# A change to a kernel

A Trainium2 kernel in raw Bass. Each change is traced through the code before it is run; then its result is given, and at the end why.

## The inputs

From the reference program:

~~~python
D_MODEL = 1024
BATCH = 1
SEQ = 256
DEPTH = 2
DEC_BATCH = 8
DEC_SEQ = 1
PAST_LEN = 2048
PAGE_SIZE = 128
D_MIX = D_MODEL
W_A = D_MIX // 2
RG_BLOCKS = 8
RG_BW = W_A // RG_BLOCKS
CONV_W = 4
RG_C = 8.0
W_B = D_MIX - W_A
HG_HEADS = 4
HG_DK = W_B // HG_HEADS
HG_DV = W_B // HG_HEADS
HK = HG_HEADS * HG_DK
HG_CHUNK = 64
D_IN = 2 * W_A + 2 * HK + 2 * W_B
D_FF = ((8 * D_MODEL // 3 + 255) // 256) * 256
N_EXPERTS = 8
TOP_K = 2
N_DENSE = (DEPTH + 1) // 2
N_MOE = DEPTH // 2
EPS = 1e-6
kernel_name = "hymba_style_rglru_hgrn2_moe_adaln_decode"
F32 = jnp.float32
_drawn_inputs = setup_inputs
def setup_inputs(seed: int = 0) -> dict:
    key = jax.random.key(seed)
    ks = iter(jax.random.split(key, 40))
    def nrm(shape, scale=1.0):
        return jax.random.normal(next(ks), shape, F32) * scale
    u = jax.random.uniform(next(ks), (DEPTH, W_A), F32, minval=0.9, maxval=0.999)
    s = u ** (1.0 / RG_C)
    rg_lambda = jnp.log(s) - jnp.log1p(-s)
    return {
        "x_prompt": nrm((BATCH, SEQ, D_MODEL)),
        "x_sample": nrm((DEC_BATCH, DEC_SEQ, D_MODEL)),
        "c_prompt": nrm((BATCH, D_MODEL)),
        "c_sample": nrm((DEC_BATCH, D_MODEL)),
        "state_rglru_h": nrm((DEPTH, DEC_BATCH, W_A)),
        "state_rglru_conv": nrm((DEPTH, DEC_BATCH, CONV_W - 1, W_A)),
        "state_hgrn": nrm((DEPTH, DEC_BATCH, HG_HEADS, HG_DK, HG_DV), 0.5),
        "mod_w": nrm((DEPTH, D_MODEL, 6 * D_MODEL), 0.5 * D_MODEL ** -0.5),
        "mod_b": nrm((DEPTH, 6 * D_MODEL), 0.02),
        "norm1_g": 1.0 + nrm((DEPTH, D_MODEL), 0.02),
        "norm2_g": 1.0 + nrm((DEPTH, D_MODEL), 0.02),
        "w_in": nrm((DEPTH, D_MODEL, D_IN), D_MODEL ** -0.5),
        "conv_w": nrm((DEPTH, CONV_W, W_A), CONV_W ** -0.5),
        "conv_b": nrm((DEPTH, W_A), 0.02),
        "rg_wa": nrm((DEPTH, RG_BLOCKS, RG_BW, RG_BW), RG_BW ** -0.5),
        "rg_ba": nrm((DEPTH, W_A), 0.02),
        "rg_wx": nrm((DEPTH, RG_BLOCKS, RG_BW, RG_BW), RG_BW ** -0.5),
        "rg_bx": nrm((DEPTH, W_A), 0.02),
        "rg_lambda": rg_lambda,
        "rg_out_g": 1.0 + nrm((DEPTH, W_A), 0.02),
        "hg_lb_logits": nrm((DEPTH, HK), 0.1),
        "hg_norm_g": 1.0 + nrm((DEPTH, W_B), 0.02),
        "w_out": nrm((DEPTH, D_MIX, D_MODEL), D_MIX ** -0.5),
        "ffn_w1": nrm((N_DENSE, D_MODEL, D_FF), D_MODEL ** -0.5),
        "ffn_w3": nrm((N_DENSE, D_MODEL, D_FF), D_MODEL ** -0.5),
        "ffn_w2": nrm((N_DENSE, D_FF, D_MODEL), D_FF ** -0.5),
        "router_w": nrm((N_MOE, D_MODEL, N_EXPERTS), D_MODEL ** -0.5),
        "moe_w1": nrm((N_MOE, N_EXPERTS, D_MODEL, D_FF), D_MODEL ** -0.5),
        "moe_w3": nrm((N_MOE, N_EXPERTS, D_MODEL, D_FF), D_MODEL ** -0.5),
        "moe_w2": nrm((N_MOE, N_EXPERTS, D_FF, D_MODEL), D_FF ** -0.5),
        "final_g": 1.0 + nrm((D_MODEL,), 0.02),
    }
def setup_inputs(seed=0):
    import zlib
    import numpy as np
    out = dict(_drawn_inputs(seed))
    spreads = {}
    factors = {'norm1_g': 2.754,
     'norm2_g': 4.389,
     'rg_ba': 8.0,
     'rg_bx': 6.847,
     'rg_out_g': 23.43,
     'hg_norm_g': 8.0,
     'final_g': 7.749}
    for name, (base, spread) in spreads.items():
        noise = np.random.default_rng([zlib.crc32(name.encode()), seed]).standard_normal(out[name].shape)
        drawn = base * np.exp(spread * noise) if base else spread * noise
        out[name] = __import__('jax').numpy.asarray(drawn.astype(out[name].dtype))
    for name, factor in factors.items():
        out[name] = (out[name] * factor).astype(out[name].dtype)
    return out
~~~

## The kernel

This version passes the check below. Parts that the changes do not touch are left out, as marked.

~~~python
import concourse.bass as bass
from concourse import mybir
from contextlib import ExitStack
D = 1024
T = 256
NS = 8
N = T + NS
P = 128
KC = D // P
L = 2
WA = 512
AC = WA // P
H = 4
U = 3072 // P
F = 2816
FC = F // P
NE = 8
CW = 4
EPS = 1e-6
COND = 1 + NS
LOT = 128
MAXLOTS = NE + 2 * N // (LOT + 1)
G = F // 256
R = 9
SLAB = 2048
LEVELS = 8
def trunk(nc, a, o):
# ... lines 28 to 30 left out
    ALU = mybir.AluOpType
    ACT = mybir.ActivationFunctionType
    AX = mybir.AxisListType
    ctx = ExitStack()
    with ctx:
        def sb(name, shape, dt=fp32):
            return ctx.enter_context(nc.sbuf_tensor(name, shape, dt))
        def sem(name):
            return ctx.enter_context(nc.semaphore(name))
        ring = sb("ring", [P, R, SLAB])
        xT = sb("xT", [P, KC, N])
        hT = sb("hT", [P, KC, N])
        par = sb("par", [P, 5 * P])
        modT = sb("modT", [P, L, 6 * KC, COND])
        uT = sb("uT", [P, U * N])
        mixed = nc.sbuf_base
        yT = sb("yT", [P, KC, N])
        AT = sb("AT", [P, 2, H, P])
        ATx = sb("ATx", [P, H, P])
        vtok = sb("vtok", [P, 2, H, P])
        S = sb("S", [P, NS * H, P])
        oT = sb("oT", [P, H, N])
        bT = sb("bT", [P, H, T])
        xaP = sb("xaP", [P, AC, CW - 1 + T])
        gw = sb("gw", [P, 2, AC, P])
        mixed_end = nc.sbuf_base
        short = nc.sbuf_base
        ar = sb("ar", [P, 7 * H * N])
# ... lines 59 to 62 left out
        before = sb("before", [P, P])
# ... lines 64 to 79 left out
        f32r = mybir.dt.float32r
        def split_at(name, n, offset, words):
            return [[nc.alloc_sbuf_tensor_at(f"{name}_{part}{i}", [P, words], f32r,
                                             offset=offset + 4 * words * (2 * i + x))
                     for i in range(n)] for x, part in enumerate(("hi", "lo"))]
        assert 6 * 4 * SLAB <= mixed_end - mixed
        wH, wL = split_at("slab", 3, mixed, SLAB)
        (hH,), (hL,) = split_at("tokens", 1, short + 4 * 4608, 1024)
        aH, aL = split_at("act", 2, short, 256)
        ps = [ctx.enter_context(nc.psum_tensor(f"ps{i}", [P, 512], fp32)) for i in range(8)]
        u = uT[:, :].rearrange("p (c n) -> p c n", n=N)
        XA, GA, QB, FB, IB, GB = (u[:, 4 * i:4 * i + 4, :] for i in range(6))
        prow = uT[:, 0:5 * P].rearrange("p (t c) -> p t c", c=P)
        xrow = uT[:, 1024:1024 + 3 * D].rearrange("p (t c) -> p t c", c=D)
        modrow = hT[0:COND, :, :].rearrange("p c n -> p (c n)")[:, 0:512].rearrange("p (i n) -> p i n", i=2)
        yrow = xrow
        act = uT[:, 0:FC * N].rearrange("p (c n) -> p c n", n=N)
        h2tok = uT[:, 0:3 * D].rearrange("p (t c) -> p t c", c=D)
        acc = uT[:, 3 * D:3 * D + KC * N].rearrange("p (c n) -> p c n", n=N)
        rt = uT[:, 5184:5184 + 24 * 3 * NE].rearrange("p (n t e) -> p n t e", t=3, e=NE)
        W4 = H * N
        def lot(i):
            return ar[:, i * W4:(i + 1) * W4].rearrange("p (h n) -> p h n", n=N)
        xc, rg, ig, ag, mu, gt, g2 = (lot(i) for i in range(7))
        LD = [ar[:, 1024 * i:1024 * (i + 1)] for i in range(2)]
        LW = [ar[:, 2048 + 1024 * i:3072 + 1024 * i] for i in range(2)]
# ... lines 106 to 113 left out
        gat = ar[:, 3456:3840].rearrange("p (t j) -> p t j", j=LOT)
        gatT = ar[:, 3840:3840 + N]
        stmp = ar[:, 4224:4608].rearrange("p (t j) -> p t j", j=LOT)
        fsg = [ar[:, 4608 + N * i:4608 + N * (i + 1)] for i in range(2)]
        sfin = ar[:, 5120:5632]
        MODB, G1, G2 = 0, 96, 112
        CWW, CB, BA, BX, LAM, OG, LBL, HG, FG, CP = 128, 160, 168, 176, 184, 192, 200, 208, 216, 224
        CS, SH, SCV = 256, 320, 384
        class Stream:
            def __init__(self):
                self.pos = self.n = 0
                self.loads = [0] * R
                self.user = [None] * R
            def take(self):
                s = self.pos % R
                before_, self.user[s] = self.user[s], self.n
                self.pos += 1
                self.n += 1
                self.loads[s] += 1
                return s, self.loads[s], before_
            def align(self):
                self.pos += -self.pos % R
        IT = 4 * R
        LS = 3 * G
        def mod_rows(n):
            return ps[0 if n < MOD_DONE[0] and n % 2 else 7][0:COND, 0:256]
        def mod_columns(n, count=1):
            o_ = 2 * COND * (n - max(x for x in (0,) + MOD_DONE if x <= n))
            return ps[6][:, o_:o_ + 2 * COND * count].rearrange("p (c b) -> p c b", b=COND)
        full = [sem(f"slot_full{i}") for i in range(R)]
        used = sem("slab_used")
# ... lines 145 to 148 left out
        s_S = sem("sample_state_loaded")
# ... lines 150 to 163 left out
        s_h = sem("h_ready")
# ... lines 165 to 201 left out
        s_osp = sem("o_sample_psum")
# ... lines 203 to 209 left out
        s_oc = sem("vector_outputs")
        s_ocp = sem("vector_outputs_transposed")
        s_or = sem("vector_output_rows")
        s_fp = sem("ffn_up_psum")
        s_fs = sem("ffn_silu")
        s_fa = sem("ffn_act")
        s_fd = sem("ffn_down_psum")
        s_fx = sem("ffn_down_used")
        s_lg = sem("logits_psum")
        s_lgc = sem("logits_used")
# ... lines 220 to 245 left out
        s_ft = sem("final_transposed")
        s_fr = sem("final_rows")
        s_out = sem("outputs_stored")
        c_dve = sem("dve_chain")
        c_lot = sem("choice_step")
        c_act = sem("act_chain")
        c_pool = sem("pool_chain")
        outs = [0]
        class Chain:
            def __init__(self, eng, s, base=0):
                self.eng, self.s, self.n, self.base = eng, s, 0, base
            def __call__(self, ins):
                self.n += 1
                ins.then_inc(self.s, 1)
                self.eng.wait_ge(self.s, self.base + self.n)
        def wide(x, n):
            return x.unsqueeze(len(x.shape)).broadcast_to(list(x.shape) + [n])
        def slots(eng, i):
            def at(t):
                s = t % R
                per = len(range(s, LS, R))
                eng.wait_ge(full[s], i * (16 * per) + 16 * (LOADS[s] + t // R + 1))
                return ring[:, s, :]
            return at
        block = ctx.enter_context(nc.Block())
        @block.sync
        def _(sp):
            st = Stream()
            def load(src, base_used=None):
                s, _, prev = st.take()
                if prev is not None:
                    sp.wait_ge(used, prev + 1)
                w = src.shape[1] * src.shape[2]
                dst = ring[:, s, 0:w].rearrange("p (k n) -> p k n", k=src.shape[1])
                sp.dma_start(dst, src).then_inc(full[s], 16)
            def projections(n0, n1):
                for n in range(n0, n1):
                    l, g = divmod(n, MG)
                    load(a["mod_w"][l].rearrange("(k p) n -> p k n", p=P)[:, :, g * 256:(g + 1) * 256])
# ... lines 285 to 337 left out
        def _(pool):
# ... lines 339 to 352 left out
                      allow_small_or_imprecise_dtypes=True))
            ch(g.iota(ar[:, 0:P].bitcast(i32), pattern=[[1, P]], base=0, channel_multiplier=0))
            ch(g.iota(ar[:, P:2 * P].bitcast(i32), pattern=[[0, P]], base=0, channel_multiplier=1))
            ch(g.memset(AT[:], 0.0))
            g.memset(xaP[:, :, 0:CW - 1], 0.0).then_inc(s_cst, 1)
            for l in range(L):
                pool.wait_ge(s_S, 16 * (l + 1))
                pool.wait_ge(s_f, l + 1)
                fb = FB[:, :, T:N].rearrange("p h b -> p b h")
# ... lines 362 to 366 left out
        def _(pe):
            st = Stream()
            mm = nc.tensor.matmul
            def slab():
                s, n, _ = st.take()
                pe.wait_ge(full[s], 16 * n)
                return ring[:, s, :]
            pe.wait_ge(s_cst, 1)
# ... lines 375 to 390 left out
            def turn_rows():
                n = mods[1]
                pe.wait_ge(s_mev, n + 1)
                if n in MOD_DONE:
                    pe.wait_ge(s_mod, MOD_DONE.index(n) + 1)
                for c in range(2):
                    last = nc.tensor.transpose(mod_columns(n)[:, c, :], modrow[:, n % 2, c * P:(c + 1) * P],
                                               ident[0:COND, 0:COND])
                last.then_inc(s_mtr, 1)
                mods[1] += 1
# ... lines 401 to 415 left out
            def mean_square(n, l):
                pe.wait_ge(s_sq, n)
                for k in range(KC):
                    last = mm(ps[0][:, 0:N], mean[D][:], yT[:, k, :], start=(k == 0), stop=(k == KC - 1))
                last.then_inc(s_ms, 1)
            def layer(l):
# ... lines 422 to 510 left out
                for b in range(NS):
                    for h in range(H):
                        c = h * NS + b
                        last = mm(ps[4][:, c:c + 1], S[:, b * H + h, :], QB[:, h, T + b:T + b + 1],
                                  start=True, stop=True)
                last.then_inc(s_osp, 1)
                project(FILL[l][3])
                pe.wait_ge(s_os, l + 1)
# ... lines 519 to 525 left out
                for g in range(4):
                    w = slab()[:, 0:2048].rearrange("p (k n) -> p k n", k=KC)
                    for m in range(2):
# ... lines 529 to 534 left out
                        if m == 0:
                            last.then_inc(s_wp, 1)
                    last.then_inc(used, 1)
                pe.wait_ge(s_oc, l + 1)
                nc.tensor.transpose(ps[4][0:80, 0:P], outc[:, :], ident[:]).then_inc(s_ocp, 1)
                mean_square(2 * l + 2, l)
                pe.wait_ge(s_h, 2 * l + 2)
            def dense():
                for g in range(G):
                    w1 = slab()[:, 0:2048].rearrange("p (k n) -> p k n", k=KC)
                    w3 = slab()[:, 0:2048].rearrange("p (k n) -> p k n", k=KC)
                    for m in range(2):
                        c = 2 * g + m
                        if c >= 3:
                            pe.wait_ge(s_fa, c - 2)
                        for x, w in enumerate((w1, w3)):
                            for k in range(KC):
                                last = mm(ps[c % 3 * 2 + x][:, 0:N], w[:, k, m * P:(m + 1) * P], hT[:, k, :],
                                          start=(k == 0), stop=(k == KC - 1))
                            if m == 0 and x == 1:
                                last.then_inc(s_fp, 1)
                            elif m == 1:
                                last.then_inc(used, 1)
                pe.wait_ge(s_fa, FC)
                for q in range(4):
                    if q >= 2:
                        pe.wait_ge(s_fx, 2 * q - 2)
                    for i, (k0, k1) in enumerate(DOWN):
                        w = slab()[:, 0:(k1 - k0) * 256].rearrange("p (k n) -> p k n", k=k1 - k0)
                        for m in range(2):
                            for k in range(k0, k1):
                                last = mm(ps[q % 2 * 2 + m][:, 0:N], w[:, k - k0, m * P:(m + 1) * P],
                                          act[:, k, :], start=(k == 0), stop=(k == FC - 1))
                            if i == 2 and m == 0:
                                last.then_inc(s_fd, 1)
                        last.then_inc(used, 1)
            def route():
                rows = (P, P, NS)
                pe.wait_ge(s_rtr, 16)
                for t in range(3):
                    for k in range(KC):
                        last = mm(ps[1][0:rows[t], t * NE:(t + 1) * NE], hT[:, k, t * P:t * P + rows[t]],
                                  rtr[:, k, :], start=(k == 0), stop=(k == KC - 1))
                last.then_inc(s_lg, 1)
                for t in range(3):
                    for q in range(2):
                        n = 2 * t + q
                        if n >= 2:
                            pe.wait_ge(s_htk, n - 1)
                        for c in range(4):
                            last = nc.tensor.transpose(ps[2 + n % 2][0:rows[t], c * P:(c + 1) * P],
                                                       hT[:, 4 * q + c, t * P:t * P + rows[t]], ident[:])
                        last.then_inc(s_htp, 1)
                pe.wait_ge(s_msk, 1)
                m = rt[:, 2]
                for t in range(3):
                    o_ = ps[0][0:rows[t], t * NE:(t + 1) * NE]
                    for s in range(t):
                        mm(o_, ones[:, 0:rows[t]], m[:, s, :], start=(s == 0), stop=False)
                    mm(o_, before[0:rows[t], 0:rows[t]], m[0:rows[t], t, :], start=(t == 0), stop=True)
                for t in range(3):
                    last = mm(ps[0][:, 3 * NE:4 * NE], ones[0:rows[t], :], m[0:rows[t], t, :],
                              start=(t == 0), stop=(t == 2))
                last.then_inc(s_rk, 1)
            def gather(n, q):
                pe.wait_ge(s_sel, n + 1)
                for c in range(4 * q, 4 * q + 4):
                    for t in range(3):
                        last = mm(ps[7][:, c % 4 * P:c % 4 * P + P],
                                  h2tok[0:ROWS[t], t, c * P:(c + 1) * P], sel[0:ROWS[t], t, :],
                                  start=(t == 0), stop=(t == 2))
                last.then_inc(s_gth, 1)
            def turn_gates():
                for t in range(3):
                    last = nc.tensor.transpose(ps[7][:, t * P:t * P + ROWS[t]], gat[0:ROWS[t], t, :],
                                               ident[0:ROWS[t], 0:ROWS[t]])
                last.then_inc(s_gTp, 1)
            def products(out, x, xl, w, wl, start, stop):
                mm(out, x, w, start=start, stop=False)
                mm(out, x, wl, start=False, stop=False)
                return mm(out, xl, w, start=False, stop=stop)
            def moe():
                pe.wait_ge(s_tab, 1)
                lots = pe.value_load(tab[0:1, 0:1], min_val=NE, max_val=MAXLOTS)
# ... lines 619 to 699 left out
        def _(act_):
            A = nc.scalar.activation
            ch = Chain(act_, c_act)
            def rows(name, tile, r0, src, n):
                act_.dma_start(prow[r0:r0 + n, tile, :], src).then_inc(s_row, 16)
            def flat(x, names):
                return x.rearrange(names, p=P)
# ... lines 707 to 729 left out
            def gate_weights(l):
                for x, name in enumerate(("rg_wa", "rg_wx")):
                    for half in range(2):
                        src = a[name][l].rearrange("(c two) i j -> two i c j", two=2)[half]
                        act_.dma_start(gw[64 * half:64 * half + 64, x, :, 64 * half:64 * half + 64], src)\
                            .then_inc(s_gw, 16)
# ... lines 736 to 751 left out
            def mod_row(count):
                for n in range(rowed[0], rowed[0] + count):
                    act_.wait_ge(used, MOD_SLAB[n] + 1)
                    A(modrow[:, n % 2, :], mod_rows(n), ACT.Copy).then_inc(s_mev, 1)
                rowed[0] += count
            mod_row(MOD_DONE[0])
            def rsqrt(out, in_):
                ch(A(out, in_, ACT.Ln, bias=eps[:, 0:1]))
                return A(out, out, ACT.Exp, scale=-0.5)
            def norm(n):
                if n == 0:
                    act_.wait_ge(s_xT, KC)
                else:
                    act_.wait_ge(s_x, n)
                A(yT[:, :, :], xT[:, :, :], ACT.Square).then_inc(s_sq, 1)
            def layer(l):
# ... lines 768 to 834 left out
                ch(A(keT[:, 0], ps[4][:, :].rearrange("p (h e) -> p h e", h=H), ACT.Copy))
                A(keT[:, 1], ps[5][:, :].rearrange("p (h e) -> p h e", h=H), ACT.Copy).then_inc(s_keT, 1)
                act_.wait_ge(s_op, l + 1)
                ch(A(oT[:, 0:2, 0:T], ps[0][:, :].rearrange("p (h t) -> p h t", h=2), ACT.Copy))
# ... lines 839 to 841 left out
                act_.wait_ge(s_kp, l + 1)
                A(sfin, ps[5][:, :], ACT.Copy).then_inc(s_sfs, 1)
                act_.wait_ge(s_sfs, l + 1)
                act_.dma_start(o["new_S_prompt"][l, 0].rearrange("h d e -> d h e"),
                               sfin.rearrange("p (h e) -> p h e", h=H)).then_inc(s_out, 16)
                outs[0] += 1
                mod_row(sum(fill[2]))
                act_.wait_ge(s_osp, l + 1)
                ch(A(oT[:, :, T:N], ps[4][:, 0:H * NS].rearrange("p (h b) -> p h b", h=H), ACT.Copy))
                A(yT[:, AC:, :], oT[:, :, :], ACT.Square).then_inc(s_os, 1)
                mod_row(fill[3])
                act_.wait_ge(s_vbd, NS * (l + 1))
                act_.dma_start(o["new_S_sample"][l].rearrange("b h d e -> d (b h) e"), S[:, :, :])\
                    .then_inc(s_out, 16)
                outs[0] += 1
                act_.wait_ge(s_oms, l + 1)
                for h in range(H):
                    ch(A(LN_OUT(h), ps[h][:, 0:N], ACT.Ln, bias=eps[:, 0:1]))
                A(ar[:, 0:W4], ar[:, 0:W4], ACT.Exp, scale=-0.5).then_inc(s_ors, 1)
                mod_row(fill[4])
                assert rowed[0] == MOD_DONE[l + 1]
                if l + 1 < L:
                    act_.wait_ge(s_out, 16 * outs[0])
                    act_.wait_ge(s_osp, l + 1)
                    act_.dma_start(S[:, :, :], a["state_hgrn"][l + 1].rearrange("b h d e -> d (b h) e"))\
                        .then_inc(s_S, 16)
                    gate_weights(l + 1)
                act_.wait_ge(s_ocp, l + 1)
                A(outr[l][:, :], ps[4][0:80, 0:P], ACT.Copy).then_inc(s_or, 1)
                act_.wait_ge(s_or, l + 1)
                for dst, r0, n_ in (
                        (o["new_h_prompt"][l, 0].rearrange("(c p) -> c p", p=P), 0, 4),
                        (o["new_h_sample"][l].rearrange("b (c p) -> (b c) p", p=P), 4, 32),
                        (o["new_conv_prompt"][l, 0].rearrange("j (c p) -> (j c) p", p=P), 36, 12)):
                    act_.dma_start(dst, outr[l][r0:r0 + n_, :]).then_inc(s_out, 16)
                    outs[0] += 1
                for b in range(NS):
                    act_.dma_start(o["new_conv_sample"][l, b, CW - 2].rearrange("(c p) -> c p", p=P),
                                   outr[l][48 + 4 * b:52 + 4 * b, :]).then_inc(s_out, 16)
                    outs[0] += 1
                norm(2 * l + 1)
                act_.wait_ge(s_ms, 3 * l + 3)
                rsqrt(rs[:, :], ps[0][:, 0:N]).then_inc(s_rs, 1)
            def LN_OUT(h):
                return ar[:, h * N:(h + 1) * N]
            layer(0)
            for c in range(FC):
                if c % 2 == 0:
                    act_.wait_ge(s_fp, c // 2 + 1)
                else:
                    act_.wait_ge(used, FFN + c + 1)
                if c >= 2:
                    act_.wait_ge(s_fa, c - 1)
                A(fsg[c % 2], ps[c % 3 * 2][:, 0:N], ACT.Silu).then_inc(s_fs, 1)
            layer(1)
            rws = (P, P, NS)
            for n in range(6):
                act_.wait_ge(s_htp, n + 1)
                A(h2tok[0:rws[n // 2], n // 2, n % 2 * 512:n % 2 * 512 + 512], ps[2 + n % 2][0:rws[n // 2], :],
                  ACT.Copy).then_inc(s_htk, 1)
            act_.wait_ge(s_red, 1)
            A(rt[:, 20, :, 0], rt[:, 19, :, 0], ACT.Exp).then_inc(s_re, 1)
# ... lines 904 to 906 left out
            def gathered(n, q):
                act_.wait_ge(s_gth, n * 2 + q + 1)
                cp(hgH[:, 4 * q:4 * q + 4, :], ps[7][:, :].rearrange("p (c j) -> p c j", c=4)).then_inc(s_hgH, 1)
            def outputs(n):
                act_.wait_ge(used, n * LS + SLABS)
                for m in range(2):
                    cp(ytok[:, m * 512:(m + 1) * 512], ps[4 + m][:, :]).then_inc(s_yt, 1)
            act_.wait_ge(s_out, 16 * outs[0])
            gathered(0, 0)
            gathered(0, 1)
            with act_.Fori(0, lots) as i:
                slot = slots(act_, i)
                for t in range(LS):
                    w = slot(t)
                    act_.wait_ge(used, i * LS + SLABS + t - 2)
                    cp(wH[t % 3][:, :], w).then_inc(s_hi, 1)
                    if t == 2:
                        outputs(i)
                    if t in FORM_AT:
                        g = FORM_AT[t]
                        act_.wait_ge(used, i * LS + SLABS + LOT_ORDER.index((0, g)) + 1)
                        if g >= 2:
                            act_.wait_ge(s_mua, i * G + g - 1)
# ... lines 930 to 939 left out
            act_.wait_ge(s_x, 2 * L)
            A(yT[:, :, :], xT[:, :, :], ACT.Square).then_inc(s_sq, 1)
            act_.wait_ge(s_ms, 3 * L + 1)
            rsqrt(rs[:, :], ps[0][:, 0:N]).then_inc(s_rs, 1)
# ... lines 944 to 954 left out
        def _(dve):
            V = nc.vector
# ... lines 957 to 1000 left out
            def mod_batch(i):
                n0, n1 = ((0,) + MOD_DONE)[i:i + 2]
                dve.wait_ge(s_mtr, n1)
                tt(modT[:, :, :, :].rearrange("p l c b -> p (l c) b")[:, 2 * n0:2 * n1, :],
                   mod_columns(n0, n1 - n0), wide(par[:, MODB + 2 * n0:MODB + 2 * n1], COND), ALU.add)\
                    .then_inc(s_mod, 1)
            mod_batch(0)
            dve.wait_ge(s_mod, 1)
            def modulate(l, which, gcol):
                sc = modT[:, l, (3 * which + 1) * KC:(3 * which + 2) * KC, :]
                shf = modT[:, l, 3 * which * KC:(3 * which + 1) * KC, :]
                ch(stt(modA[:, :, :], sc, 1.0, wide(par[:, gcol + KC * l:gcol + KC * (l + 1)], COND),
                       ALU.add, ALU.mult))
                dve.wait_ge(s_rs, 3 * l + (1 if which == 0 else 3))
                ch(tt(hT[:, :, :], xT[:, :, :], rs[:, :].unsqueeze(1).broadcast_to([P, KC, N]), ALU.mult))
                for c in range(KC):
                    ts(hT[:, c, 0:T], hT[:, c, 0:T], modA[:, c, 0:1], shf[:, c, 0:1], ALU.mult, ALU.add)
                ch(tt(hT[:, :, T:N], hT[:, :, T:N], modA[:, :, 1:COND], ALU.mult))
                tt(hT[:, :, T:N], hT[:, :, T:N], shf[:, :, 1:COND], ALU.add).then_inc(s_h, 1)
            def residual(l, part, c, bank):
                gate = modT[:, l, (3 * part + 2) * KC + c, :]
                stt(xT[:, c, 0:T], bank[:, 0:T], gate[:, 0:1], xT[:, c, 0:T], ALU.mult, ALU.add)
                ch(tt(sm[:, 11, 0:NS], bank[:, T:N], gate[:, 1:COND], ALU.mult))
                return tt(xT[:, c, T:N], xT[:, c, T:N], sm[:, 11, 0:NS], ALU.add)
            def layer(l):
                modulate(l, 0, G1)
                dve.wait_ge(s_fe, l + 1)
                ch(ts(FB, FB, 1.0, None, ALU.add))
                ch(V.reciprocal(FB, FB))
                for h in range(H):
                    ins = ts(FB[:, h, :], FB[:, h, :], omlb[:, l, h:h + 1], lb[:, l, h:h + 1], ALU.mult, ALU.add)
                ch(ins)
                ch(ts(oT[:, :, 0:T], FB[:, :, 0:T], 2.0 ** -60, None, ALU.max))
                ts(bT[:, :, :], FB[:, :, 0:T], 2.0 ** -60, None, ALU.min).then_inc(s_f, 1)
                dve.wait_ge(s_tq, l + 1)
                ch(stt(QB, g2, 1.0, QB, ALU.add, ALU.mult))
# ... lines 1037 to 1110 left out
                def diff(v):
                    h2 = 1 << (v - 1)
                    b4 = bT[:, :, :].rearrange("p h (n two i) -> p (h n) two i", two=2, i=h2)
                    d4 = LD[v % 2].rearrange("p (n two i) -> p n two i", two=2, i=h2)
                    mid = b4[:, :, 0, h2 - 1:h2]
                    n = b4.shape[1]
                    midb = mid.broadcast_to([P, n, h2])
                    ch(tt(d4[:, :, 1, :], b4[:, :, 1, :], midb, ALU.subtract))
                    tt(d4[:, :, 0, :], midb, b4[:, :, 0, :], ALU.subtract).then_inc(s_ld, 1)
                def take(v):
                    dve.wait_ge(s_lp, (LEVELS + 1) * l + v + 1)
                    if l or v:
                        dve.wait_ge(s_lc, (LEVELS + 1) * l + v)
                    if v == LEVELS:
                        V.tensor_copy(ATx[:, :, :], ps[0][:, :].rearrange("p (h t) -> p h t", h=H))\
                            .then_inc(s_lc, 1)
                        return
                    for t in range(2):
                        ins = V.copy_predicated(AT[:, t], mask[:, v, :].unsqueeze(1).broadcast_to([P, H, P]),
                                                ps[2 * (v % 2) + t][:, :].rearrange("p (h t) -> p h t", h=H))
                    ins.then_inc(s_lc, 1)
# ... lines 1132 to 1161 left out
                ch(tt(yT[:, AC:, :], oT[:, :, :], ar[:, 0:W4].rearrange("p (h n) -> p h n", n=N), ALU.mult))
                tt(yT[:, AC:, :], yT[:, AC:, :], GB, ALU.mult).then_inc(s_y, 1)
                mod_batch(l + 1)
                dve.wait_ge(s_mod, l + 2)
                for c in range(KC):
                    if c % 2 == 0:
                        dve.wait_ge(s_wp, 4 * l + c // 2 + 1)
                    else:
                        dve.wait_ge(used, W_OUT[l] + c // 2 + 1)
                    if c:
                        dve.wait_ge(s_x1, KC * l + c)
                    ins = residual(l, 0, c, ps[c % 4])
                    ins.then_inc(s_x1, 1)
                dve.wait_ge(s_x1, KC * (l + 1))
                dve.sem_inc(s_x, 1)
                modulate(l, 1, G2)
            layer(0)
            for c in range(FC):
                dve.wait_ge(s_fs, c + 1)
                tt(act[:, c, :], fsg[c % 2], ps[c % 3 * 2 + 1][:, 0:N], ALU.mult).then_inc(s_fa, 1)
            for c in range(KC):
                if c % 2 == 0:
                    dve.wait_ge(s_fd, c // 2 + 1)
                else:
                    dve.wait_ge(used, FFN + 2 * G + 3 * (c // 2 + 1))
                if c:
                    dve.wait_ge(s_fx, c)
                residual(0, 1, c, ps[c // 2 % 2 * 2 + c % 2]).then_inc(s_fx, 1)
            dve.wait_ge(s_fx, KC)
            dve.sem_inc(s_x, 1)
            layer(1)
# ... lines 1193 to 1207 left out
            tt(MSK, OH0, OH1, ALU.add).then_inc(s_msk, 1)
            tt(rt[:, 19, :, 0], TOP[:, :, 1], TOP[:, :, 0], ALU.subtract).then_inc(s_red, 1)
            dve.wait_ge(s_re, 1)
            ch(ts(wts[:, :, 0], rt[:, 20, :, 0], 1.0, None, ALU.add))
# ... lines 1212 to 1246 left out
            def gathered(n, q):
                dve.wait_ge(s_hgH, n * 2 + q + 1)
                tt(hgL[:, 4 * q:4 * q + 4, :], ps[7][:, :].rearrange("p (c j) -> p c j", c=4),
                   hgH[:, 4 * q:4 * q + 4, :].bitcast(fp32), ALU.subtract).then_inc(s_hgL, 1)
            TILES = [(slice(0, ROWS[t]), t) for t in range(3)]
# ... lines 1252 to 1270 left out
            with dve.Fori(0, lots) as i:
                slot = slots(dve, i)
                for t in range(LS):
# ... lines 1274 to 1298 left out
                    if t in CHOOSE_AT:
                        step = CHOOSE_AT[t]
                        dve.wait_ge(c_lot, i * 2 + step) if step else dve.wait_ge(s_sel, i + 1)
                        choice(step).then_inc(c_lot if step < 2 else s_sel, 1)
                gathered(i + 1, 1)
            for c in range(KC):
# ... lines 1305 to 1315 left out
ORDER = (3, 2, 0, 4, 1, 5)
ORDER_SLABS = tuple(2 * g + h for g in ORDER for h in range(2))
DOWN = ((0, 8), (8, 16), (16, 22))
PARAM_LOADS = 4 + 7 + 4 + 2
LN64 = 6 * 0.6931471805599453
MG = 24
MOD_DONE = (8, 32, 48)
FILL = ((4, (1,) * 9, (1,) * 8, 2, 1), (4, (1,) * 9, (0, 0, 0, 0, 0, 0, 0, 1), 1, 1))
assert all(a + sum(b) + sum(c) + d + e == MOD_DONE[l + 1] - MOD_DONE[l]
           for l, (a, b, c, d, e) in enumerate(FILL))
W_IN = (MOD_DONE[0], MOD_DONE[1] + 16 + 34)
W_OUT = tuple(W_IN[l] + 12 + MOD_DONE[l + 1] - MOD_DONE[l] for l in range(2))
FFN = W_OUT[0] + 4
assert FFN + 34 == W_IN[1]
MOD_SLAB = tuple(range(8)) + tuple(W_IN[l] + 12 + i for l in range(2) for i in range(MOD_DONE[l + 1] - MOD_DONE[l]))
SLABS = W_OUT[1] + 4
def _loads():
    n = [0] * R
    for pos in range(SLABS):
        n[pos % R] += 1
    return n
LOADS = _loads()
ROWS = (P, P, NS)
LOT_ORDER = tuple(x for g in range(G) for x in ([(0, g), (1, g)] + ([(2, g - 1)] if g else []))) + ((2, G - 1),)
FORM_AT = {LOT_ORDER.index((0, g + 1)) if g < G - 1 else 3 * G - 1: g for g in range(G)}
TURN_AT = {LOT_ORDER.index((0, g + 1)) if g < G - 1 else 3 * G - 2: g for g in range(G)}
SCATTER_AT = {4 + 2 * c: c for c in range(KC)}
ADD_AT = {t + 3: c for t, c in SCATTER_AT.items()}
CHOOSE_AT = {25 + k: k for k in range(3)}
GATES_AT = 22
DOWN_AT = {LOT_ORDER.index((2, g)): g for g in range(G)}
_INS = ["x_prompt", "x_sample", "c_prompt", "c_sample", "state_rglru_h", "state_rglru_conv", "state_hgrn",
# ... lines 1348 to 1350 left out
_OUTS = [("y_prompt", (1, T, D)), ("y_sample", (NS, 1, D)), ("new_h_prompt", (L, 1, WA)),
# ... lines 1352 to 1354 left out
def kernel(**inputs):
# ... lines 1356 to 1359 left out
    arrays, ins, outs = {}, {}, {}
    for name in _INS:
        x = np.ascontiguousarray(inputs[name])
        arrays[f"in_{name}"] = x
        ins[name] = nc.dram_tensor(f"in_{name}", x.shape, mybir.dt.from_np(x.dtype), kind="ExternalInput").ap()
    for name, shape in _OUTS:
        outs[name] = nc.dram_tensor(f"out_{name}", shape, mybir.dt.float32, kind="ExternalOutput").ap()
# ... lines 1367 to 1370 left out
~~~

## The check

Each version is built for the chip and then run in the instruction-level simulator with its race detector on. The run must end, and the outputs must be finite and agree with the reference within bounds. A version can fail by a data race, a semaphore race, a deadlock, NaN or inf, wrong values, a read of memory that it has not written, or a refusal by the build. The simulator fills memory that was never written with NaN and refuses most reads of bytes that still belong to an earlier tile.

## Change 1, to the kernel above

~~~diff
--- before.py
+++ after.py
@@ -39,18 +39,21 @@
             return ctx.enter_context(nc.semaphore(name))
         ring = sb("ring", [P, R, SLAB])
         xT = sb("xT", [P, KC, N])
+        h_at = nc.sbuf_base
         hT = sb("hT", [P, KC, N])
         par = sb("par", [P, 5 * P])
         modT = sb("modT", [P, L, 6 * KC, COND])
+        u_at = nc.sbuf_base
         uT = sb("uT", [P, U * N])
         mixed = nc.sbuf_base
-        yT = sb("yT", [P, KC, N])
         AT = sb("AT", [P, 2, H, P])
         ATx = sb("ATx", [P, H, P])
         vtok = sb("vtok", [P, 2, H, P])
         S = sb("S", [P, NS * H, P])
         oT = sb("oT", [P, H, N])
         bT = sb("bT", [P, H, T])
+        yT = sb("yT", [P, KC, N])
+        kept = nc.sbuf_base
         xaP = sb("xaP", [P, AC, CW - 1 + T])
         gw = sb("gw", [P, 2, AC, P])
         mixed_end = nc.sbuf_base
@@ -86,6 +89,10 @@
         wH, wL = split_at("slab", 3, mixed, SLAB)
         (hH,), (hL,) = split_at("tokens", 1, short + 4 * 4608, 1024)
         aH, aL = split_at("act", 2, short, 256)
+        assert 4 * (4 * SLAB + KC * N) <= kept - mixed
+        fhH, fhL, faH, faL = (nc.alloc_sbuf_tensor_at(name, [P, n, N], f32r, offset=at_) for name, n, at_ in (
+            ("h_hi", KC, mixed + 16 * SLAB), ("h_lo", KC, h_at), ("ffn_act_hi", FC, u_at),
+            ("ffn_act_lo", FC, short)))
         ps = [ctx.enter_context(nc.psum_tensor(f"ps{i}", [P, 512], fp32)) for i in range(8)]
         u = uT[:, :].rearrange("p (c n) -> p c n", n=N)
         XA, GA, QB, FB, IB, GB = (u[:, 4 * i:4 * i + 4, :] for i in range(6))
@@ -93,7 +100,6 @@
         xrow = uT[:, 1024:1024 + 3 * D].rearrange("p (t c) -> p t c", c=D)
         modrow = hT[0:COND, :, :].rearrange("p c n -> p (c n)")[:, 0:512].rearrange("p (i n) -> p i n", i=2)
         yrow = xrow
-        act = uT[:, 0:FC * N].rearrange("p (c n) -> p c n", n=N)
         h2tok = uT[:, 0:3 * D].rearrange("p (t c) -> p t c", c=D)
         acc = uT[:, 3 * D:3 * D + KC * N].rearrange("p (c n) -> p c n", n=N)
         rt = uT[:, 5184:5184 + 24 * 3 * NE].rearrange("p (n t e) -> p n t e", t=3, e=NE)
@@ -114,7 +120,7 @@
         gat = ar[:, 3456:3840].rearrange("p (t j) -> p t j", j=LOT)
         gatT = ar[:, 3840:3840 + N]
         stmp = ar[:, 4224:4608].rearrange("p (t j) -> p t j", j=LOT)
-        fsg = [ar[:, 4608 + N * i:4608 + N * (i + 1)] for i in range(2)]
+        fsg, fac = ([ar[:, (FC + i + k) * N:(FC + i + k + 1) * N] for i in range(2)] for k in (0, 2))
         sfin = ar[:, 5120:5632]
         MODB, G1, G2 = 0, 96, 112
         CWW, CB, BA, BX, LAM, OG, LBL, HG, FG, CP = 128, 160, 168, 176, 184, 192, 200, 208, 216, 224
@@ -210,10 +216,14 @@
         s_oc = sem("vector_outputs")
         s_ocp = sem("vector_outputs_transposed")
         s_or = sem("vector_output_rows")
-        s_fp = sem("ffn_up_psum")
+        s_fhH = sem("h_hi")
+        s_fhL = sem("h_lo")
+        s_fwH = sem("ffn_slab_hi")
+        s_fwL = sem("ffn_slab_lo")
         s_fs = sem("ffn_silu")
         s_fa = sem("ffn_act")
-        s_fd = sem("ffn_down_psum")
+        s_faH = sem("ffn_act_hi")
+        s_faL = sem("ffn_act_lo")
         s_fx = sem("ffn_down_used")
         s_lg = sem("logits_psum")
         s_lgc = sem("logits_used")
@@ -246,6 +256,7 @@
         s_ft = sem("final_transposed")
         s_fr = sem("final_rows")
         s_out = sem("outputs_stored")
+        s_st = sem("states_stored")
         c_dve = sem("dve_chain")
         c_lot = sem("choice_step")
         c_act = sem("act_chain")
@@ -353,7 +364,6 @@
                       allow_small_or_imprecise_dtypes=True))
             ch(g.iota(ar[:, 0:P].bitcast(i32), pattern=[[1, P]], base=0, channel_multiplier=0))
             ch(g.iota(ar[:, P:2 * P].bitcast(i32), pattern=[[0, P]], base=0, channel_multiplier=1))
-            ch(g.memset(AT[:], 0.0))
             g.memset(xaP[:, :, 0:CW - 1], 0.0).then_inc(s_cst, 1)
             for l in range(L):
                 pool.wait_ge(s_S, 16 * (l + 1))
@@ -539,35 +549,43 @@
                 nc.tensor.transpose(ps[4][0:80, 0:P], outc[:, :], ident[:]).then_inc(s_ocp, 1)
                 mean_square(2 * l + 2, l)
                 pe.wait_ge(s_h, 2 * l + 2)
+            def products(out, x, xl, w, wl, start, stop):
+                mm(out, x, w, start=start, stop=False)
+                mm(out, x, wl, start=False, stop=False)
+                return mm(out, xl, w, start=False, stop=stop)
             def dense():
-                for g in range(G):
-                    w1 = slab()[:, 0:2048].rearrange("p (k n) -> p k n", k=KC)
-                    w3 = slab()[:, 0:2048].rearrange("p (k n) -> p k n", k=KC)
-                    for m in range(2):
-                        c = 2 * g + m
-                        if c >= 3:
-                            pe.wait_ge(s_fa, c - 2)
-                        for x, w in enumerate((w1, w3)):
+                pe.wait_ge(s_fhL, 2)
+                for d in range(FS):
+                    slab()
+                    pe.wait_ge(s_fwL, d + 1)
+                    if d < 2 * G:
+                        g, x = divmod(d, 2)
+                        if x == 0 and g >= 2:
+                            pe.wait_ge(s_fa, 2 * g - 2)
+                        w, wl = (y[d % 2][:, :].rearrange("p (k n) -> p k n", k=KC) for y in (wH, wL))
+                        for m in range(2):
+                            ms = slice(m * P, (m + 1) * P)
                             for k in range(KC):
-                                last = mm(ps[c % 3 * 2 + x][:, 0:N], w[:, k, m * P:(m + 1) * P], hT[:, k, :],
-                                          start=(k == 0), stop=(k == KC - 1))
-                            if m == 0 and x == 1:
-                                last.then_inc(s_fp, 1)
-                            elif m == 1:
-                                last.then_inc(used, 1)
-                pe.wait_ge(s_fa, FC)
-                for q in range(4):
-                    if q >= 2:
-                        pe.wait_ge(s_fx, 2 * q - 2)
-                    for i, (k0, k1) in enumerate(DOWN):
-                        w = slab()[:, 0:(k1 - k0) * 256].rearrange("p (k n) -> p k n", k=k1 - k0)
+                                last = products(ps[g % 2 * 4 + x * 2 + m][:, 0:N], w[:, k, ms], wl[:, k, ms],
+                                                fhH[:, k, :], fhL[:, k, :], k == 0, k == KC - 1)
+                    else:
+                        q, i = divmod(d - 2 * G, 3)
+                        k0, k1 = DOWN[i]
+                        if i == 0:
+                            if q < 2:
+                                pe.wait_ge(s_fa, FC - 2 + 2 * q)
+                            else:
+                                pe.wait_ge(s_fx, 2 * q - 2)
+                        pe.wait_ge(s_faL, k1)
+                        w, wl = (y[d % 2][:, 0:(k1 - k0) * 256].rearrange("p (k n) -> p k n", k=k1 - k0)
+                                 for y in (wH, wL))
                         for m in range(2):
+                            ms = slice(m * P, (m + 1) * P)
                             for k in range(k0, k1):
-                                last = mm(ps[q % 2 * 2 + m][:, 0:N], w[:, k - k0, m * P:(m + 1) * P],
-                                          act[:, k, :], start=(k == 0), stop=(k == FC - 1))
-                            if i == 2 and m == 0:
-                                last.then_inc(s_fd, 1)
-                        last.then_inc(used, 1)
+                                last = products(ps[(q + 1) % 2 * 4 + m][:, 0:N], w[:, k - k0, ms],
+                                                wl[:, k - k0, ms], faH[:, k, :], faL[:, k, :],
+                                                k == 0, k == FC - 1)
+                    last.then_inc(used, 1)
             def route():
                 rows = (P, P, NS)
                 pe.wait_ge(s_rtr, 16)
@@ -609,10 +627,6 @@
                     last = nc.tensor.transpose(ps[7][:, t * P:t * P + ROWS[t]], gat[0:ROWS[t], t, :],
                                                ident[0:ROWS[t], 0:ROWS[t]])
                 last.then_inc(s_gTp, 1)
-            def products(out, x, xl, w, wl, start, stop):
-                mm(out, x, w, start=start, stop=False)
-                mm(out, x, wl, start=False, stop=False)
-                return mm(out, xl, w, start=False, stop=stop)
             def moe():
                 pe.wait_ge(s_tab, 1)
                 lots = pe.value_load(tab[0:1, 0:1], min_val=NE, max_val=MAXLOTS)
@@ -843,8 +857,7 @@
                 A(sfin, ps[5][:, :], ACT.Copy).then_inc(s_sfs, 1)
                 act_.wait_ge(s_sfs, l + 1)
                 act_.dma_start(o["new_S_prompt"][l, 0].rearrange("h d e -> d h e"),
-                               sfin.rearrange("p (h e) -> p h e", h=H)).then_inc(s_out, 16)
-                outs[0] += 1
+                               sfin.rearrange("p (h e) -> p h e", h=H)).then_inc(s_st, 16)
                 mod_row(sum(fill[2]))
                 act_.wait_ge(s_osp, l + 1)
                 ch(A(oT[:, :, T:N], ps[4][:, 0:H * NS].rearrange("p (h b) -> p h b", h=H), ACT.Copy))
@@ -852,8 +865,7 @@
                 mod_row(fill[3])
                 act_.wait_ge(s_vbd, NS * (l + 1))
                 act_.dma_start(o["new_S_sample"][l].rearrange("b h d e -> d (b h) e"), S[:, :, :])\
-                    .then_inc(s_out, 16)
-                outs[0] += 1
+                    .then_inc(s_st, 16)
                 act_.wait_ge(s_oms, l + 1)
                 for h in range(H):
                     ch(A(LN_OUT(h), ps[h][:, 0:N], ACT.Ln, bias=eps[:, 0:1]))
@@ -861,10 +873,6 @@
                 mod_row(fill[4])
                 assert rowed[0] == MOD_DONE[l + 1]
                 if l + 1 < L:
-                    act_.wait_ge(s_out, 16 * outs[0])
-                    act_.wait_ge(s_osp, l + 1)
-                    act_.dma_start(S[:, :, :], a["state_hgrn"][l + 1].rearrange("b h d e -> d (b h) e"))\
-                        .then_inc(s_S, 16)
                     gate_weights(l + 1)
                 act_.wait_ge(s_ocp, l + 1)
                 A(outr[l][:, :], ps[4][0:80, 0:P], ACT.Copy).then_inc(s_or, 1)
@@ -880,19 +888,39 @@
                                    outr[l][48 + 4 * b:52 + 4 * b, :]).then_inc(s_out, 16)
                     outs[0] += 1
                 norm(2 * l + 1)
+                if l == 0:
+                    act_.wait_ge(s_st, 2 * 16)
+                    for d in range(2):
+                        ffn_slab(d)
                 act_.wait_ge(s_ms, 3 * l + 3)
                 rsqrt(rs[:, :], ps[0][:, 0:N]).then_inc(s_rs, 1)
             def LN_OUT(h):
                 return ar[:, h * N:(h + 1) * N]
+            def ffn_slab(d):
+                s_, loads, width = FFN_SLOT[d]
+                act_.wait_ge(full[s_], 16 * loads)
+                if d >= 2:
+                    act_.wait_ge(used, FFN + d - 1)
+                A(wH[d % 2][:, 0:width], ring[:, s_, 0:width], ACT.Copy).then_inc(s_fwH, 1)
             layer(0)
-            for c in range(FC):
-                if c % 2 == 0:
-                    act_.wait_ge(s_fp, c // 2 + 1)
-                else:
-                    act_.wait_ge(used, FFN + c + 1)
-                if c >= 2:
-                    act_.wait_ge(s_fa, c - 1)
-                A(fsg[c % 2], ps[c % 3 * 2][:, 0:N], ACT.Silu).then_inc(s_fs, 1)
+            for half in range(2):
+                act_.wait_ge(s_h, 2)
+                c = slice(4 * half, 4 * half + 4)
+                A(fhH[:, c, :], hT[:, c, :], ACT.Copy).then_inc(s_fhH, 1)
+            for d in range(2, FS):
+                ffn_slab(d)
+                if d % 2 == 0 and d <= 2 * G:
+                    g = d // 2 - 1
+                    act_.wait_ge(s_fa, 2 * g) if g else None
+                    for m in range(2):
+                        A(fsg[m], ps[g % 2 * 4 + m][:, 0:N], ACT.Silu).then_inc(s_fs, 1)
+                if d % 2 == 0 and 4 <= d <= 2 * G + 2:
+                    g = d // 2 - 2
+                    for m in range(2):
+                        act_.wait_ge(s_fa, 2 * g + m + 1)
+                        A(faH[:, 2 * g + m, :], fac[m], ACT.Copy).then_inc(s_faH, 1)
+            act_.wait_ge(used, FFN + FS)
+            act_.dma_start(S[:, :, :], a["state_hgrn"][1].rearrange("b h d e -> d (b h) e")).then_inc(s_S, 16)
             layer(1)
             rws = (P, P, NS)
             for n in range(6):
@@ -911,7 +939,7 @@
                 act_.wait_ge(used, n * LS + SLABS)
                 for m in range(2):
                     cp(ytok[:, m * 512:(m + 1) * 512], ps[4 + m][:, :]).then_inc(s_yt, 1)
-            act_.wait_ge(s_out, 16 * outs[0])
+            act_.wait_ge(s_st, 2 * 16 * L)
             gathered(0, 0)
             gathered(0, 1)
             with act_.Fori(0, lots) as i:
@@ -1024,6 +1052,7 @@
                 return tt(xT[:, c, T:N], xT[:, c, T:N], sm[:, 11, 0:NS], ALU.add)
             def layer(l):
                 modulate(l, 0, G1)
+                ch(V.memset(AT[:, :, :, :], 0.0))
                 dve.wait_ge(s_fe, l + 1)
                 ch(ts(FB, FB, 1.0, None, ALU.add))
                 ch(V.reciprocal(FB, FB))
@@ -1174,19 +1203,45 @@
                     ins.then_inc(s_x1, 1)
                 dve.wait_ge(s_x1, KC * (l + 1))
                 dve.sem_inc(s_x, 1)
+                if l == 0:
+                    for d in range(2):
+                        ffn_slab(d)
                 modulate(l, 1, G2)
+            def ffn_slab(d):
+                s_, _, width = FFN_SLOT[d]
+                dve.wait_ge(s_fwH, d + 1)
+                tt(wL[d % 2][:, 0:width], ring[:, s_, 0:width], wH[d % 2][:, 0:width].bitcast(fp32),
+                   ALU.subtract).then_inc(s_fwL, 1)
+            def ffn_residual(q):
+                dve.wait_ge(used, FFN + 2 * G + 3 * q + 3)
+                for c in (2 * q, 2 * q + 1):
+                    if c:
+                        dve.wait_ge(s_fx, c)
+                    residual(0, 1, c, ps[(q + 1) % 2 * 4 + c % 2]).then_inc(s_fx, 1)
             layer(0)
-            for c in range(FC):
-                dve.wait_ge(s_fs, c + 1)
-                tt(act[:, c, :], fsg[c % 2], ps[c % 3 * 2 + 1][:, 0:N], ALU.mult).then_inc(s_fa, 1)
-            for c in range(KC):
-                if c % 2 == 0:
-                    dve.wait_ge(s_fd, c // 2 + 1)
-                else:
-                    dve.wait_ge(used, FFN + 2 * G + 3 * (c // 2 + 1))
-                if c:
-                    dve.wait_ge(s_fx, c)
-                residual(0, 1, c, ps[c // 2 % 2 * 2 + c % 2]).then_inc(s_fx, 1)
+            for half in range(2):
+                dve.wait_ge(s_fhH, half + 1)
+                c = slice(4 * half, 4 * half + 4)
+                tt(fhL[:, c, :], hT[:, c, :], fhH[:, c, :].bitcast(fp32), ALU.subtract).then_inc(s_fhL, 1)
+            for d in range(2, FS):
+                ffn_slab(d)
+                if d % 2 and d <= 2 * G + 1:
+                    g = d // 2 - 1
+                    dve.wait_ge(used, FFN + 2 * g + 2)
+                    for m in range(2):
+                        dve.wait_ge(s_fs, 2 * g + m + 1)
+                        if g:
+                            dve.wait_ge(s_faL, 2 * g - 1 + m)
+                        tt(fac[m], fsg[m], ps[g % 2 * 4 + 2 + m][:, 0:N], ALU.mult).then_inc(s_fa, 1)
+                if d % 2 == 0 and 4 <= d <= 2 * G + 2:
+                    g = d // 2 - 2
+                    for m in range(2):
+                        dve.wait_ge(s_faH, 2 * g + m + 1)
+                        tt(faL[:, 2 * g + m, :], fac[m], faH[:, 2 * g + m, :].bitcast(fp32), ALU.subtract)\
+                            .then_inc(s_faL, 1)
+                if d >= 2 * G + 4 and (d - 2 * G - 4) % 3 == 0:
+                    ffn_residual((d - 2 * G - 4) // 3)
+            ffn_residual(3)
             dve.wait_ge(s_fx, KC)
             dve.sem_inc(s_x, 1)
             layer(1)
@@ -1326,7 +1381,10 @@
 W_IN = (MOD_DONE[0], MOD_DONE[1] + 16 + 34)
 W_OUT = tuple(W_IN[l] + 12 + MOD_DONE[l + 1] - MOD_DONE[l] for l in range(2))
 FFN = W_OUT[0] + 4
-assert FFN + 34 == W_IN[1]
+FS = 2 * G + 4 * len(DOWN)
+assert FFN + FS == W_IN[1]
+FFN_SLOT = [((FFN + d) % R, (FFN + d) // R + 1, SLAB if d < 2 * G else
+             256 * (DOWN[(d - 2 * G) % 3][1] - DOWN[(d - 2 * G) % 3][0])) for d in range(FS)]
 MOD_SLAB = tuple(range(8)) + tuple(W_IN[l] + 12 + i for l in range(2) for i in range(MOD_DONE[l + 1] - MOD_DONE[l]))
 SLABS = W_OUT[1] + 4
 def _loads():
~~~

### Trace

1. Hunks in diff order.
- Allocation: `h_at`, `u_at`, `kept` added; `yT` moves behind `bT`.
- Aliases: `fhH` at `mixed + 16 * SLAB`, `fhL` on `hT`, `faH` on `uT`, `faL` on `ar`. `act` is dropped, `fsg` moves, `fac` is new.
- Semaphores: `s_fp` and `s_fd` go; `s_fhH`, `s_fhL`, `s_fwH`, `s_fwL`, `s_faH`, `s_faL`, `s_st` come.
- Pool loses the AT memset; DVE gains one per layer.
- PE: `products` moves up, `dense` is rewritten on f32r halves.
- ACT: state stores count on `s_st`; S reload moves after the FFN; slab casts, silu and act casts are added.
- DVE: low halves, products and residuals are interleaved. Constants `FS` and `FFN_SLOT` are new.

2. Layout in words from `mixed`: AT 0–1024, ATx –1536, vtok –2560, S –6656, oT –7712, bT –8736, yT –10848, xaP –11884, gw 11888–12912. The new assert needs 8192 + 2112 = 10304 ≤ 10848. The old one needs 12288 ≤ 12912. `wH[0]` is 0–2048, `wL[0]` –4096, `wH[1]` –6144, `wL[1]` –8192, and `fhH` 8192–10304. xaP's zero columns and gw lie past all of them, so layer 1 still finds both. `faH` takes 22*264 = 5808 of uT's 6336 words; `faL` takes ar 0–5808, and fsg/fac 5808–6864 of 7392. The four do not overlap.

3. Constants: FFN = 8+12+24+4 = 48, FS = 22+12 = 34, 48+34 = 82 = `W_IN[1]`. Slab d sits at position 48+d, with `loads` = position//9 + 1, which matches `Stream` with one `used` per slab. Down widths are 2048, 2048 and 1536.

4. Are slabs 0 and 1 cast over live layer-0 data? ACT runs them after `norm(1)`, which waits `s_x`, after `s_ocp` (PE past every layer-0 read of AT, vtok, S, yT by the out projection), and after `act_.wait_ge(s_st, 2 * 16)`. That count needs both stores, of sfin and S, in full; the Trainium skill's DMA page says only the full count proves completion, and 32 is the total of all issued. PE may still read yT for mean_square, but yT begins at 8736 and `wL[1]` ends at 8192. DVE's `wL` writes wait `s_fwH`, so they inherit those orders.

5. Does that early cast make a cycle? `norm` raises `s_sq` before the casts, so PE can do mean_square. DVE raises `s_x` before its own `ffn_slab(0..1)`. ACT then gives `s_rs`, and DVE's `modulate` follows. SP needs `used` only nine slabs back. No cycle.

6. `fhH` overlaps bT and yT. ACT writes it after `act_.wait_ge(s_h, 2)`, which follows `s_rs`, hence `s_ms`, hence PE's yT reads. `fhL` overwrites `hT` in place, element on element, half by half, after `s_fhH`; ACT's second half reads other columns. PE waits `s_fhL` 2.

7. Up loop, first trips. PE g=0 uses banks 0–3, g=1 banks 4–7. ACT at d=2 waits used ≥ 49 (slab 0), rewrites `wH[0]`, then silus g=0 from banks 0,1. DVE at d=3 waits used ≥ 50 and reads banks 2,3. ACT at d=4 waits used 51 and `s_fa` 2 before reusing fsg, then casts fac into `faH`. PE g=2 waits `s_fa` ≥ 2, that is both g=0 products, which also imply both silus. DVE g=1 waits `s_faL` ≥ 1 and 2 before rewriting `fac`; that implies `s_faH` too. All banks and buffers are ordered.

8. Middle trip g=5: ACT d=12 waits used 48+11 = 59 (slab 10), `s_fa` ≥ 10 from DVE d=11. DVE d=13 waits used 60, `s_fs` 11 and 12, `s_faL` 9 and 10, given at its own d=12 (g=4). PE slab 14 waits `s_fa` 12, given by that same d=13. DVE's d=13 first needs `s_fwH` 14, which needs slab 11, and PE slab 11 needs only `s_fwL` 12. No loop.

9. Handover: DVE d=23 makes g=10's products. PE slab 22 (q=0, banks 4,5) waits `s_fa` 20, so g=9's products on banks 4–7 are read, and `s_faL` 8, available since d=10. Slab 23 waits `s_faL` 16 (d=18). Slab 24 waits 22, given at DVE d=24 after `wL` for slab 24; ACT d=24 needs only slab 22. Slab 25 (banks 0,1) waits `s_fa` 22, covering g=10.

10. Residuals: DVE d=26 (q=0) waits used 48+25 (slab 24), reads banks 4,5. Slab 28 waits `s_fx` 2. d=29 gives q=1 and `s_fx` 4 before slab 31; ACT's d=29 needs slab 27, free. d=32 gives q=2; q=3 waits used 82. Bank formulas agree: (q+1)%2*4+m on both sides. The scratch `sm[:, 11]` is protected by `dve.wait_ge(s_fx, c)`.

11. Legality: f32r outputs from ACT copies and DVE subtracts feed PE, as in the MoE path's `hgL`. Each product reads one PSUM tensor and one SBUF tensor. 264 fp32 columns fit a bank. `ffn_slab`, `products` and the constants are defined before they are called. Tensor and semaphore share names such as `h_hi`; whether the builder minds is not printed.

12. Bank 6 and 7 are new to the FFN. Layer 0's mod columns in bank 6 are consumed at `dve.wait_ge(s_mod, l + 2)`, and the next batch restarts at offset 0. Bank 7 was read by ACT's earlier mod_row. Nothing carries over.

13. Layer 1: ACT waits `used` ≥ 82 before reloading S and before writing yT; DVE is past used 82 before writing hT, AT, oT, bT and ar. The AT memset stands in `layer`, chained, before either layer's `copy_predicated`, and comes after PE's last read of `wH[0]`. Removed Pool memset left `s_cst` on the xaP memset. `s_S` still reaches 32 for Pool. Deadlock with Pool? It waits for both, and no FFN step waits for Pool.

14. Dropped waits: `gate_weights(1)` lost the `s_out` wait, but gw has no store, and ACT already passed `s_osp` and `s_oms`, behind PE's gates. Before MoE, `s_st` ≥ 64 covers two stores in each of two layers. The conv/h stores read `outr[l]`, indexed per layer; its address is in a left-out line. The final wait is also left out.

15. yT under MoE: now it lies under `wH[2]`/`wL[2]`. ACT's first MoE write follows its layer-1 `s_ms` wait, and the final Square waits `s_x` 4, after DVE's last additions, which depend on PE's last down products.

16. Forecast: no fault found. The riskiest access is the slab cast over AT, vtok and S before layer 0 fully ends, closed by `act_.wait_ge(s_st, 2 * 16)` together with `s_ocp`. What remains is unseen: `outr`'s place and name sharing. A pass is expected.

Verdict before the run: it passes the check (chance of passing: 86 in 100).

### Result

The version passed the check.

## Why change 1 passed

A near version failed with a semaphore race:

~~~text
SemaphoreRace: Activation (I-5722) waits for semaphore $217 outputs_stored >= 64, which can be met by Activation (I-5444) (incremented it to 16), Activation (I-5445) (incremented it to 32), Activation (I-5662) (incremented it to 48), Activation (I-5688) (incremented it to 64) and also by Activation (I-5715) (incremented it to 192), Activation (I-5716) (incremented it to 208), Activation (I-5717) (incremented it to 224), Activation (I-5718) (incremented it to 240): on hardware the wait may pass after either.
~~~

From that version to this one:

~~~diff
--- before.py
+++ after.py
@@ -257,4 +257,5 @@
         s_fr = sem("final_rows")
         s_out = sem("outputs_stored")
+        s_st = sem("states_stored")
         c_dve = sem("dve_chain")
         c_lot = sem("choice_step")
@@ -857,6 +858,5 @@
                 act_.wait_ge(s_sfs, l + 1)
                 act_.dma_start(o["new_S_prompt"][l, 0].rearrange("h d e -> d h e"),
-                               sfin.rearrange("p (h e) -> p h e", h=H)).then_inc(s_out, 16)
-                outs[0] += 1
+                               sfin.rearrange("p (h e) -> p h e", h=H)).then_inc(s_st, 16)
                 mod_row(sum(fill[2]))
                 act_.wait_ge(s_osp, l + 1)
@@ -866,6 +866,5 @@
                 act_.wait_ge(s_vbd, NS * (l + 1))
                 act_.dma_start(o["new_S_sample"][l].rearrange("b h d e -> d (b h) e"), S[:, :, :])\
-                    .then_inc(s_out, 16)
-                outs[0] += 1
+                    .then_inc(s_st, 16)
                 act_.wait_ge(s_oms, l + 1)
                 for h in range(H):
@@ -874,5 +873,4 @@
                 mod_row(fill[4])
                 assert rowed[0] == MOD_DONE[l + 1]
-                stored = outs[0]
                 if l + 1 < L:
                     gate_weights(l + 1)
@@ -892,5 +890,5 @@
                 norm(2 * l + 1)
                 if l == 0:
-                    act_.wait_ge(s_out, 16 * stored)
+                    act_.wait_ge(s_st, 2 * 16)
                     for d in range(2):
                         ffn_slab(d)
@@ -942,5 +940,5 @@
                 for m in range(2):
                     cp(ytok[:, m * 512:(m + 1) * 512], ps[4 + m][:, :]).then_inc(s_yt, 1)
-            act_.wait_ge(s_out, 16 * outs[0])
+            act_.wait_ge(s_st, 2 * 16 * L)
             gathered(0, 0)
             gathered(0, 1)
~~~

The riskiest place is the early cast in layer 0. ACT's `ffn_slab(0)` and `ffn_slab(1)` write `wH[0]` and `wH[1]`, and DVE then fills `wL`. `wH[1]` and both `wL` tiles lie over the memory of S (`wH[0]` covers AT, ATx and part of vtok), and without a wait the DMA storing S could still be reading it. The line that orders this is `act_.wait_ge(s_st, 2 * 16)`. At that point exactly two DMAs that increment `s_st` have been issued, the stores of `sfin` and of S, so 32 can only mean that both are complete.

The near version put both stores on `s_out` and waited for `16 * stored`. It took `stored` before the `outr` stores but waited after issuing them. Layer 0 issues 3 + 8 = 11 of those, and 64 + 11 × 16 = 240, the top value in the message. The message says that the wait for 64 can be met by I-5444, I-5445, I-5662 and I-5688, and also by I-5715 to I-5718. I-5662 and I-5688 are likely the two state stores, and I-5715 to I-5718 the last four `outr` stores.

The rule behind the message: a wait must not be satisfiable by an increment that it did not count and that is ordered neither after the wait nor after the increments that it counted. The Trainium skill's DMA page gives the mechanism: later DMAs' early engine completions fill a shared count.

The kernel before the change waited on `16 * outs[0]` before any `outr` store of that layer was issued, so that count was the full total.

On a chip. No chip run of this version is shown, and a pass in the simulator leaves that open.

The trace in hindsight. Step 4 decided it: it asked for both stores "in full" and noted that "32 is the total of all issued", which is the property that the near version lacked. It did not mention that the `outr` stores issued in between are kept off that semaphore.

Two steps overstate with "only". Step 8, "needs only `s_fwL` 12": `slab()` also waits on `full[s]`, though that is already implied. Step 9, "ACT d=24 needs only slab 22": its casts also wait for `s_fa` 21 and 22, which DVE supplies at d=23, so no cycle follows.

The pass settles step 11's doubt about tensors and semaphores that share names. The place of `outr` and the final wait in step 14 rested on left-out lines; the pass shows only that the simulator met no fault there.

To carry over. When a wait guards reuse of a buffer that a DMA is storing, check that its count covers every increment issued so far on that semaphore, except those ordered after the increments that it counts. If later DMAs on the same semaphore are issued before the wait and are not ordered after the counted increments, their completions can fill the count.
